# A change to a kernel

A Trainium2 kernel in raw Bass. Each change is traced through the code before it is run; then its result is given, and at the end why.

## The inputs

From the reference program:

~~~python
D_MODEL = 2048
BATCH = 1
SEQ = 256
DEPTH = 1
CHUNK = 64
N_META = 16
HEAD_DIM = 128
SB_HEADS = 8
FOX_HEADS = 8
SB_WIDTH = SB_HEADS * HEAD_DIM
FOX_WIDTH = FOX_HEADS * HEAD_DIM
MIX_WIDTH = SB_WIDTH + FOX_WIDTH
C_IN = 3 * SB_WIDTH + 4 * FOX_WIDTH + FOX_HEADS
Q_BLOCK = 128
PEER_HEADS = 8
PEER_TOPK = 16
N_KEYS = 128
N_EXPERTS = N_KEYS * N_KEYS
D_KEY = 256
PEER_BLOCK = 128
EPS = 1e-6
N_ATTN_HEADS = 8
ATTN_WIDTH = N_ATTN_HEADS * HEAD_DIM
MOBA_BLOCK = 256
MOBA_TOPK = 3
Q_CHUNK = 32
ROPE_THETA = 10000.0
SSM_WIDTH = D_MODEL // 2
SSM_GROUP = 16
SSM_GROUPS = SSM_WIDTH // SSM_GROUP
SSM_STATE = 64
FFN_HIDDEN = 5632
CONV_WIDTH = 3
N_BRANCHES = 2
N_MOD = 6
IN_WIDTH = 3 * ATTN_WIDTH + SSM_WIDTH + N_BRANCHES * D_MODEL
NEG_INF = -1e30
_drawn_inputs = setup_inputs
def setup_inputs(seed=0):
    out = dict(first_inputs(seed))
    for name, value in second_inputs(seed + 1).items():
        if name != "x":
            out[name + "_2"] = value
    return out
def setup_inputs(seed=0):
    import zlib
    import numpy as np
    out = dict(_drawn_inputs(seed))
    spreads = {}
    factors = {'fox_q_gain': 4.75,
     'fox_k_gain': 5.353,
     'sb_out_gain': 2.991,
     'fox_out_gain': 4.491,
     'norm_ffn': 2.714,
     'b_mod_2': 7.94,
     'norm1_g_2': 8.0,
     'q_norm_g_2': 8.0,
     'k_norm_g_2': 8.0,
     'ssm_lambda_re_2': 64.0,
     'ssm_lambda_im_2': 64.0,
     'ssm_log_dt_2': 64.0,
     'ssm_b_re_2': 64.0,
     'ssm_b_im_2': 64.0,
     'ssm_c_re_2': 64.0,
     'ssm_c_im_2': 64.0,
     'w_glu_2': 3.336,
     'b_glu_2': 196.793,
     'norm2_g_2': 8.0,
     'conv_b_2': 33.473}
    for name, (base, spread) in spreads.items():
        noise = np.random.default_rng([zlib.crc32(name.encode()), seed]).standard_normal(out[name].shape)
        drawn = base * np.exp(spread * noise) if base else spread * noise
        out[name] = __import__('jax').numpy.asarray(drawn.astype(out[name].dtype))
    for name, factor in factors.items():
        out[name] = (out[name] * factor).astype(out[name].dtype)
    return out
~~~

## The kernel

This version passes the check below. Parts that the changes do not touch are left out, as marked.

~~~python
from contextlib import ExitStack, contextmanager
import numpy as np
import concourse.bass as bass
from concourse import mybir
F32 = mybir.dt.float32
F32R = mybir.dt.float32r
BF16 = mybir.dt.bfloat16
I32 = mybir.dt.int32
U32 = mybir.dt.uint32
ALU = mybir.AluOpType
ACT = mybir.ActivationFunctionType
AX = mybir.AxisListType
P = 128
SEQ = 256
META = 16
KEYS = META + SEQ
D = 2048
KC = D // P
HEADS = 8
# ... lines 20 to 27 left out
N_SUB = 128
# ... lines 29 to 33 left out
MOD_RING = 4
# ... lines 35 to 46 left out
STREAM = [("w_in", 112), ("w_out", 32), ("w_query", 32), ("peer_u", 256), ("peer_v", 256), ("w_in_2", 128),
          ("w_glu", 8), ("w_attn_br", 16), ("w_ssm_br", 16), ("w_out_2", 32), ("w_up", 176), ("w_down", 88)]
FIRST = {}
_n = 0
for _name, _halves in STREAM:
    FIRST[_name] = _n
# ... lines 53 to 55 left out
class Steps:
    def __init__(self, eng, sem):
        self.eng, self.sem, self.done, self.turn = eng, sem, 0, 0
    def link(self, ins):
        ins.then_inc(self.sem, 1)
        self.done += 1
        self.eng.wait_ge(self.sem, self.turn + self.done)
    @contextmanager
    def loop(self, turns, links, first=0):
# ... lines 65 to 73 left out
def build(nc, d, out):
    ctx = ExitStack()
    with ctx:
        def sb(name, shape, dt=F32):
            return ctx.enter_context(nc.sbuf_tensor(name, shape, dt))
# ... lines 79 to 87 left out
        at_big = -(-nc.sbuf_base // 32) * 32
        big = sb("big", [P, 128 * SEQ])
        ident = sb("ident", [P, P])
# ... lines 91 to 95 left out
        swap = sb("swap", [P, P])
        ramp = sb("ramp", [P, SEQ])
        onecol = sb("onecol", [P, 63])
        at_causal = -(-nc.sbuf_base // 32) * 32
        causal = sb("causal", [P, 2, KEYS])
        vecs = sb("vecs", [P, 240])
# ... lines 102 to 110 stand in the diff
        posi = late[:, 352:608].bitcast(I32)
        lamp = late[:, 608:768].rearrange("p (a b) -> p a b", a=5)
# ... lines 113 to 118 stand in the diff
            n = 1
            for s in shape:
                n *= s
            assert start + n <= 128 * SEQ
            v = big[:, start:start + n]
            if len(shape) == 1:
# ... lines 125 to 143 left out
        fox_P, fox_PT, fox_vn = region(13056, 416), region(13472, 640), region(14112, 384)
        fox_sum, sb_sum = region(14496, SEQ), region(14752, SEQ)
# ... lines 146 to 151 stand in the diff
        modring_mid, modmid = region(16 * KEYS, 2, D), region(12544, D)
        ask_hi = nc.alloc_sbuf_tensor_at("ask_hi", [P, KC, SEQ], F32R, offset=at_big + 4 * 8448)
        ask_lo = nc.alloc_sbuf_tensor_at("ask_lo", [P, KC, SEQ], F32R, offset=at_big + 4 * 14592)
        fox_hi = nc.alloc_sbuf_tensor_at("fox_hi", [P, 8, SEQ], F32R, offset=at_big + 4 * 24320)
        fox_lo = nc.alloc_sbuf_tensor_at("fox_lo", [P, 8, SEQ], F32R, offset=at_big + 4 * 26368)
        hm = region(0, KC, SEQ)
        up_base = small_t[:, 0:2, :].rearrange("p a b -> p (a b)")
        ga = region(0, N_SUB, SEQ)
# ... lines 160 to 170 left out
        rows_bf = nc.alloc_sbuf_tensor_at("rows_bf", [P, 4, P], BF16, offset=at_rstd)
        rows_one = rows_bf[:, :, :]
        cols_three = [nc.alloc_sbuf_tensor_at(f"cols_three_{t}", [P, 3, P], BF16, offset=offset)
                      for t, offset in enumerate((at_causal, at_causal + 768, at_rstd + 4 * KEYS, at_late + 2048))]
        weight_parts = nc.alloc_sbuf_tensor_at("weight_parts", [P, 3, SEQ], BF16, offset=at_scrap)
# ... lines 176 to 181 stand in the diff
        lam_sin, lam_sinh = rstd[:, 1, 0:32], rstd[:, 1, 32:64]
        modring_late = region(0, MOD_RING, D)
# ... lines 184 to 217 left out
        x1_saved, x1_back, x0_again = sem("x1_saved"), sem("x1_back"), sem("x0_again")
# ... lines 219 to 241 left out
        decay_ready, decay_turned, decay_kept = (sem("decay_" + n) for n in "ready turned kept".split())
        head_sum = sem("head_sum")
        head_var = sem("head_var")
        head_rstd = sem("head_rstd")
        head_wide = sem("head_wide")
        qk_ready = sem("qk_ready")
        sb_z, sb_soft, sb_vt, sb_v, sb_log, sb_after, sb_logw, sb_expw, sb_out, sb_free, sb_squared, sb_added, sb_summed = (
            sem("sb_" + n) for n in "z soft vt v log after logw expw out free squared added summed".split())
# ... lines 250 to 252 left out
        ma_staged, ma_scores, ma_v, ma_max, ma_exp, ma_p, ma_pt, ma_ptc, ma_out = (
            sem("ma_" + n) for n in "staged scores v max exp p pt ptc out".split())
# ... lines 255 to 259 left out
        row_ready, best_ready, best_exp, picks_done, picks_turned, picks_ready = (
            sem("pk_" + n) for n in "row best exp done turned ready".split())
        cols_hot, rows_hot, gates_done, gates_used, gelu_used = (
            sem("g_" + n) for n in "cols rows done used gelu".split())
# ... lines 264 to 266 left out
        ang_ready, sin_ready, rot_sq, swapped, rot_done = (sem("r_" + n) for n in "ang sin sq swapped done".split())
# ... lines 268 to 300 left out
        def _(pool):
# ... lines 302 to 373 left out
            pool.wait_ge(stage_lo, N_SUB)
# ... lines 375 to 381 left out
        def _(pe):
# ... lines 383 to 386 left out
            def dense(name, chunk0, width, turns=None, inputs=None):
                first, n = turns or (0, dict(STREAM)[name] // 8)
# ... lines 389 to 398 left out
            def head_sums(of, width, bank):
                for i in range(4):
                    for q in range(4):
                        o = width - of[4 * i + q].shape[-1]
                        last = pe.matmul(PS[32 * q:32 * q + 32, bank, o:width], onecol[:, 31 - i:63 - i], of[4 * i + q],
# ... lines 404 to 415 stand in the diff
                if True:
                    for c in range(4):
                        pe.wait_ge(banks_free, g * 4 + (chunk0 + c + 1))
                        for half in range(2):
                            for kc in range(8):
# ... lines 421 to 427 left out
                                hi, lo = (hhi[:, half * 8:, o:], hlo[:, half * 8:, o:]) if halves is None else halves[half]
# ... lines 429 to 463 left out
            def spread(name, turns, first, staged):
                h0_ = FIRST[name]
                def body(g, opening):
                    for b in range(4):
                        pe.wait_ge(stage_lo, g * 4 + (staged + b + 1))
                        for half in range(2):
                            if opening and b == 0 and half == 1:
                                pe.wait_ge(banks_free, 4 + 336 + 2 * FC)
                            for m in range(8):
                                if m % 4 == 0:
                                    pe.wait_ge(lo_ready, g * 16 + 2 * (RING + h0_ + 2 * b + half) + m // 4 + 1)
                                mm = half * 8 + m
                                at_ = slice(m * P, (m + 1) * P)
                                last = three(PS[:, (mm // 2 + 4) % 8, (mm % 2) * SEQ:(mm % 2 + 1) * SEQ], whi[:, half, at_],
                                             wlo[:, half, at_], hhi[:, b % 2, META:], hlo[:, b % 2, META:],
                                             opening and b == 0 and mm % 2 == 0, False, skip_group_check=True)
                                if m % 4 == 3:
                                    last.then_inc(quarters_used, 1)
                if first:
# ... lines 483 to 491 stand in the diff
                        for half in range(2):
                            for q in range(2):
                                pe.wait_ge(lo_ready, g * 16 + 2 * (RING + h0_ + 2 * b + half) + q + 1)
                                for t in range(2):
                                    o_ = slice(META + t * P, META + (t + 1) * P)
                                    bank = PS[:, t * 4 + half * 2 + q, :]
                                    pe.matmul(bank, hhi[:, b % 2, o_], whi[:, half, quarter(q)], start=opens, stop=False, skip_group_check=True)
                                    pe.matmul(bank, hhi[:, b % 2, o_], wlo[:, half, quarter(q)], start=False, stop=False, skip_group_check=True)
# ... lines 500 to 508 stand in the diff
                                     start=True, stop=True)
# ... lines 510 to 517 left out
            pe.matmul(PS[:, 6, 0:KEYS], ones[:, :], rstd[:, 1, :], start=True, stop=True).then_inc(sums, 1)
            def fox_scores(h):
                pe.wait_ge(qk_ready, 2 * h + 2)
                pe.wait_ge(fa_ptc, 2 * h)
                for t in range(2):
# ... lines 523 to 529 stand in the diff
                for k in range(2):
                    pe.transpose(PS[:, 3, k * P:(k + 1) * P], fox_v[:, h, META + k * P:META + (k + 1) * P], ident[:, :])
                pe.transpose(PS[0:META, 3, 2 * P:3 * P], fox_v[:, h, 0:META], ident[:, :]).then_inc(fa_vt, 1)
# ... lines 533 to 547 left out
            def fox_square_sum():
                pe.wait_ge(fa_added, HEADS - 2)
                pe.matmul(PS[:, 4, SEQ:2 * SEQ], ones[:, :], fox_sum, start=True, stop=False)
                pe.wait_ge(fa_squared, HEADS)
# ... lines 552 to 580 left out
            def sb_square_sum():
                pe.wait_ge(sb_added, HEADS - 2)
                pe.matmul(PS[:, 7, SEQ:2 * SEQ], ones[:, :], sb_sum, start=True, stop=False)
                pe.wait_ge(sb_squared, HEADS)
                pe.matmul(PS[:, 7, SEQ:2 * SEQ], ones[:, :], sb_sq, start=False, stop=True).then_inc(sb_summed, 1)
            def beside_in(c):
# ... lines 587 to 591 left out
                if c == 7:
                    pe.wait_ge(decay_ready, 1)
                    for t in range(2):
                        last = pe.transpose(PS[:, 5, t * HEADS:(t + 1) * HEADS], sumf[:, META + t * P:META + (t + 1) * P],
                                            ident[0:HEADS, 0:HEADS])
                    last.then_inc(decay_turned, 1)
                if c == 16:
                    pe.wait_ge(banks_free, 4 + 16)
                    head_sums([sq16[:, 8 + n, :] if n < 8 else sq16[:, n - 8, META:] for n in range(16)], KEYS, 7)
# ... lines 601 to 608 stand in the diff
                        fox_values(h)
                    if c == f:
# ... lines 611 to 632 left out
            for n in range(KC):
                pe.wait_ge(banks_free, 56 + n + 1)
                for half in range(2):
                    hi, lo = (fox_hi, fox_lo) if half == 0 else (hhi[:, 0:8, META:], hlo[:, 0:8, META:])
# ... lines 637 to 668 left out
            for n in range(6):
                pe.transpose(PS[:, 4 + n // 4, (n % 4) * P:(n % 4 + 1) * P], sel[:, n % 3, n // 3, :],
                             ident[:, :]).then_inc(picks_turned, 1)
# ... lines 672 to 686 left out
            for k in range(4):
                pe.wait_ge(rows_hot, BESIDE + min(k + 1, 2))
                pe.wait_ge(cols_hot, BESIDE + k + 1)
# ... lines 690 to 697 stand in the diff
                    for t in range(2):
# ... lines 699 to 704 stand in the diff
            last.then_inc(sums, 1)
            pe.wait_ge(modw_used, N_MOD * KC + MOD_RING)
# ... lines 707 to 717 left out
            def read_out(n):
# ... lines 719 to 721 left out
                for k, (part, of) in enumerate(((0, ta), (2, tb), (1, q_), (1, p))):
                    for q in range(4):
                        last = pe.matmul(PS[32 * q:32 * q + 32, 6, 0:SEQ], cc[:, part, 4 * n + q, :], of[:, q, :],
                                         start=k == 0, stop=k == 3)
# ... lines 726 to 738 stand in the diff
                pe.wait_ge(qk_ready, 16 + r + 1)
# ... lines 740 to 833 left out
        def _(sc):
# ... lines 835 to 843 left out
            def copy_out(name, chunk0, tiles, at, dst, func, width):
                with sc.Fori(0, tiles // 4) as g:
                    for k in range(4):
                        split(g, FIRST[name] + 2 * at, 2 * k + 2)
                        sc.wait_ge(quarters_used, g * 16 + 2 * (PAIRS + FIRST[name] + 2 * (at + k + 1)))
                        f(dst(g * 4 + (at + k)), PS[:, k, 0:width], func).then_inc(banks_free, 1)
            def copy_squares(name, dst, squares_to, width, turns=(0, 4)):
                with sc.Fori(*turns) as g:
                    for k in range(4):
                        split(g, FIRST[name], 2 * k + 2)
# ... lines 854 to 861 stand in the diff
                    for k in range(4):
                        split(g, FIRST[name], 2 * k + 2)
            def split_input(n, src, base, group, o, shift=None):
                for k in range(src.shape[1] // group):
                    sc.wait_ge(in_f32, n + k + 1)
                    if shift is not None:
# ... lines 868 to 873 left out
            def spread_in(name, turns, of, staged, last, lead=0, of_lead=None, beside=None):
                def body(g, end, of, to=None):
                    for k in range(4):
                        if not (end and k == 3):
                            sc.wait_ge(quarters_used, g * 16 + 2 * (PAIRS + FIRST[name] + 2 * k))
                            f(hhi[:, (k + 1) % 2, META:], to if to is not None and k == 3 else of(g * 4 + (k + 1)),
                              ACT.Copy).then_inc(stage_hi, 1)
                        if not (end and last and k == 3):
                            split(g, FIRST[name], 2 * k + 2)
                if lead:
                    f(hhi[:, 0, META:], of_lead(0), ACT.Copy).then_inc(stage_hi, 1)
                    with sc.Fori(0, lead - 1) as g:
                        body(g, False, of_lead)
                    body(lead - 1, False, of_lead, of(4 * lead))
                    sc.wait_ge(stage_lo, 4 * lead)
                    sc.dma_start(x2[:, :, :], d["x1"]).then_inc(x1_back, 16)
                if beside is not None:
                    for g in range(lead, 9):
                        body(g, False, of)
                        beside(g)
                    lead = 9
                with sc.Fori(lead, turns - 1) as g:
                    body(g, False, of)
                body(turns - 1, True, of)
            def root(n):
                sc.wait_ge(var_ready, n)
                f(rstd[:, 0, :], rstd[:, 0, :], ACT.Sqrt).then_inc(rstd_ready, 1)
# ... lines 901 to 911 left out
            def split_quarter(m, q):
                if q == 0:
                    sc.wait_ge(raw_in[m % RING], 16 * (m // RING + 1))
                sc.wait_ge(quarters_used, 2 * m + q + 1)
                f(whi[:, m % PAIRS, quarter(q)], raw[:, m % RING, quarter(q)], ACT.Copy).then_inc(hi_ready, 1)
            def split_half(m):
                for q in range(2):
                    split_quarter(m, q)
            def beside_in(c):
                if c == 5:
                    sc.wait_ge(flog_in, 1)
                    s.link(f(logt, logf, ACT.Abs))
# ... lines 924 to 930 stand in the diff
                for h in range(HEADS):
# ... lines 932 to 968 left out
                if c == 49:
                    sc.wait_ge(mvar, 1)
                    f(rstd[:, 0, 0:SEQ], rstd[:, 0, 0:SEQ], ACT.Sqrt).then_inc(mrstd, 1)
                if c == 53:
# ... lines 973 to 975 left out
                    f(rstd[:, 1, 0:SEQ], rstd[:, 1, 0:SEQ], ACT.Sqrt).then_inc(mrstd, 1)
# ... lines 977 to 1029 left out
            def gelus(g, start, k):
                split(g, FIRST["peer_u"] + 2 * start, 2 * k + 2)
                sc.wait_ge(quarters_used, g * 16 + 2 * (PAIRS + FIRST["peer_u"] + 2 * (start + k + 1)))
                f(ga[:, g * 4 + (start + k), :], PS[:, k, 0:SEQ], ACT.Gelu).then_inc(banks_free, 1)
# ... lines 1034 to 1054 left out
            for c in range(GATED, N_SUB):
# ... lines 1056 to 1068 left out
                f(ga[:, c, 4 * b:], PS[:, c % 4, 4 * b:SEQ], ACT.Gelu).then_inc(banks_free, 1)
            sc.wait_ge(quarters_used, 2 * (PAIRS + FIRST["peer_v"]))
# ... lines 1071 to 1077 left out
            def state_steps(g):
# ... lines 1079 to 1086 left out
                elif g == 7:
                    sc.wait_ge(lam_b, 1)
# ... lines 1089 to 1102 stand in the diff
                if n >= 2 and at == 0:
                    sc.wait_ge(s5_x, n - 1)
# ... lines 1105 to 1157 left out
            for c in range(64):
                beside_in_2(c)
                for at in range(4):
# ... lines 1161 to 1167 stand in the diff
                if c == 48:
                    sc.wait_ge(s5_y, 8)
# ... lines 1170 to 1206 left out
            f(early[:, 0, :, SEQ:SEQ + 2], mod[:, 48:64].unsqueeze(2).to_broadcast([P, KC, 2]), ACT.Copy).then_inc(early_hi, 1)
# ... lines 1208 to 1266 left out
        def _(dv):
# ... lines 1268 to 1273 left out
            def split(g, first, n):
                for k in range(2):
                    m = first + n + k
                    for q in range(2):
                        dv.wait_ge(hi_ready, g * 16 + (2 * m + q + 1))
                        dv.tensor_tensor(wlo[:, m % PAIRS, quarter(q)], raw[:, m % RING, quarter(q)],
                                         whi[:, m % PAIRS, quarter(q)], ALU.subtract).then_inc(lo_ready, 1)
# ... lines 1281 to 1284 left out
            def split_input(n, src, base, group, o):
                for k in range(src.shape[1] // group):
                    dv.wait_ge(in_hi, n + k + 1)
                    where = slice(base + k * group, base + (k + 1) * group)
                    dv.tensor_tensor(hlo[:, where, o:], src[:, k * group:(k + 1) * group, :], hhi[:, where, o:],
                                     ALU.subtract).then_inc(in_ready, 1)
            def spread_in(name, turns, of, staged, last, lead=0, of_lead=None, beside=None):
                def body(g, end, of, to=None, beside=None):
                    for k in range(4):
                        if not (end and k == 3):
                            dv.wait_ge(stage_hi, g * 4 + (staged + k + 2))
                            dv.tensor_tensor(hlo[:, (k + 1) % 2, META:],
                                             to if to is not None and k == 3 else of(g * 4 + (k + 1)), hhi[:, (k + 1) % 2, META:],
                                             ALU.subtract).then_inc(stage_lo, 1)
                        if not (end and last and k == 3):
                            split(g, FIRST[name], 2 * k + 2)
                        if beside is not None:
                            beside(g, k)
                if lead:
                    dv.wait_ge(stage_hi, staged + 1)
                    dv.tensor_tensor(hlo[:, 0, META:], of_lead(0), hhi[:, 0, META:], ALU.subtract).then_inc(stage_lo, 1)
                    with dv.Fori(0, lead - 1) as g:
                        body(g, False, of_lead)
                    body(lead - 1, False, of_lead, of(4 * lead))
                if beside is not None:
                    for g in range(lead, turns - 1):
                        body(g, False, of, None, beside)
                else:
                    with dv.Fori(lead, turns - 1) as g:
                        body(g, False, of)
                body(turns - 1, True, of)
            def normalise(turn, width, x, h, group0, gain, shift=None, bank=7):
                o = KEYS - width
                dv.wait_ge(sums, turn)
                link(dv.tensor_scalar(rstd[:, 1, 0:width], PS[:, bank, 0:width], 1.0 / D, EPS, ALU.mult, ALU.add))
                dv.reciprocal(rstd[:, 0, 0:width], rstd[:, 1, 0:width]).then_inc(var_ready, 1)
                def first_split(k):
                    m, q = k // 2, k % 2
                    dv.wait_ge(hi_ready, 2 * m + q + 1)
                    dv.tensor_tensor(wlo[:, m, quarter(q)], raw[:, m, quarter(q)], whi[:, m, quarter(q)],
                                     ALU.subtract).then_inc(lo_ready, 1)
                if turn == 1:
                    first_split(0)
                dv.wait_ge(rstd_ready, turn)
                def low(k):
                    dv.wait_ge(in_hi, group0 + k + 1)
                    if shift is None:
                        dv.tensor_tensor(hlo[:, 4 * k:4 * k + 4, o:], h[:, 4 * k:4 * k + 4, :], hhi[:, 4 * k:4 * k + 4, o:],
                                         ALU.subtract).then_inc(in_ready, 1)
# ... lines 1334 to 1337 left out
                for k in range(4):
# ... lines 1339 to 1341 left out
                    if turn == 1 and k < 3:
                        first_split(k + 1)
                    if k > 0:
                        low(k - 1)
                low(3)
            def head_variance(turn, width, bank=4):
# ... lines 1348 to 1353 stand in the diff
            def reduce_angle(ang, num):
# ... lines 1355 to 1361 left out
            link(dv.memset(rstd[:, :, :], 1.0))
# ... lines 1363 to 1366 left out
            for n, one in enumerate((s5_gel, ma_free, ma_free, rot_done, act_ready)):
# ... lines 1368 to 1373 stand in the diff
            vec = lambda c: vecs[:, c:c + 1]
            dv.wait_ge(sums_by_four, 1)
            dv.tensor_scalar(rstd[:, 1, :], PS[:, 7, 0:KEYS], 1.0 / 32, None, ALU.mult).then_inc(sums_kept, 1)
            normalise(1, KEYS, x0, h0, 0, lambda c: vec(V_MIX + c), None, 6)
            dv.wait_ge(c_ready, 1)
            def accumulate(part, kc, acc, row):
# ... lines 1380 to 1386 left out
            def split_quarter(m, q):
                dv.wait_ge(hi_ready, 2 * m + q + 1)
                dv.tensor_tensor(wlo[:, m % PAIRS, quarter(q)], raw[:, m % RING, quarter(q)],
                                 whi[:, m % PAIRS, quarter(q)], ALU.subtract).then_inc(lo_ready, 1)
# ... lines 1391 to 1393 left out
            def one_variance(part, of):
                link(dv.tensor_scalar(rstd[:, part, 0:SEQ], of, 1.0 / 1024, EPS, ALU.mult, ALU.add))
                dv.reciprocal(rstd[:, part, 0:SEQ], rstd[:, part, 0:SEQ]).then_inc(mvar, 1)
            def fox_mask(h):
                first, second = fox_P[:, 0:META + P], fox_P[:, META + P:]
# ... lines 1399 to 1405 left out
            def fox_weigh(h):
                first, second = fox_P[:, 0:META + P], fox_P[:, META + P:]
# ... lines 1408 to 1423 left out
            def beside_in(c):
# ... lines 1425 to 1427 left out
                if c == 4:
                    dv.wait_ge(flog, 1)
                    dv.tensor_scalar(logf, PS[0:HEADS, 5, 0:KEYS], vecs[0:HEADS, V_BF:V_BF + 1], None, ALU.add).then_inc(flog_in, 1)
                    dv.tensor_scalar(vec(V_QG), vec(V_QG), SCALE, None, ALU.mult)
                if c == 6:
# ... lines 1433 to 1439 stand in the diff
                    link(dv.tensor_scalar(cap, seen, -1.0, None, ALU.add))
                    dv.tensor_scalar(cap, cap, 1e30, None, ALU.mult)
                if c == 9:
                    dv.memset(sb_k[:, :, KEYS:], 0.0)
# ... lines 1444 to 1449 stand in the diff
                    head_scale(2 * h + 1, 7, fox_k[:, h, :], vec(V_KG))
                for h in range(HEADS):
# ... lines 1452 to 1480 left out
                if c in (54, 55):
                    if c == 54:
                        dv.wait_ge(in_hi, SPLITS["h"] + 1)
                        dv.tensor_tensor(fox_lo[:, 0:4, :], fox_y[:, 0:4, :], fox_hi[:, 0:4, :], ALU.subtract).then_inc(in_ready, 1)
# ... lines 1485 to 1503 left out
            dv.tensor_tensor(fox_lo[:, 7, :], fox_y[:, 7, :], fox_hi[:, 7, :], ALU.subtract).then_inc(in_ready, 3)
            split_half(113)
            dv.wait_ge(x0_again, 16)
            def ask_low_tile(c):
                dv.wait_ge(ask_high, c + 1)
                dv.scalar_tensor_tensor(ask_lo[:, c, :], xT[:, c, META:], vec(V_FFN + c), ask_hi[:, c, :],
                                        ALU.mult, ALU.subtract).then_inc(ask_low, 1)
# ... lines 1511 to 1522 left out
            def low_tiles(k):
                dv.wait_ge(in_hi, SPLITS["merged"] + k + 1)
                tiles = slice(4 * k, 4 * k + 4)
                dv.tensor_tensor(hlo[:, tiles, META:], hm[:, tiles, :], hhi[:, tiles, META:], ALU.subtract).then_inc(in_ready, 1)
# ... lines 1527 to 1530 left out
            for c in range(KC):
                split_half(FIRST["w_query"] + 2 * c + 2)
                if c == 1:
                    dv.wait_ge(sums, 2)
                    link(dv.tensor_scalar(rstd[:, 1, 0:SEQ], PS[:, 7, 0:SEQ], 1.0 / D, EPS, ALU.mult, ALU.add))
                    dv.reciprocal(rstd[:, 0, 0:SEQ], rstd[:, 1, 0:SEQ]).then_inc(var_ready, 1)
# ... lines 1537 to 1552 left out
            def low(u, n):
# ... lines 1554 to 1650 left out
            def gate_late(c):
                n = 4 * (c - GATED)
                dv.wait_ge(gates_used, 4 + c - GATED)
                dv.tensor_tensor(ga[:, c, 0:n], ga[:, c, 0:n], late_gelu[:, 0:n], ALU.mult).then_inc(gelu_used, 1)
# ... lines 1655 to 1665 left out
            dv.wait_ge(quarters_used, 2 * (PAIRS + FIRST["peer_v"]))
# ... lines 1667 to 1685 left out
            def beside_values(g, k):
# ... lines 1687 to 1713 left out
                if 14 <= g < 30 and k < 3:
                    part, kc = divmod(3 * (g - 14) + k, KC)
                    acc, row = modlate[:, part, :], modring_late[:, kc % MOD_RING, :]
# ... lines 1717 to 1719 left out
                    if kc == 0:
                        i = dv.tensor_scalar(acc, row, small[:, 8:9], None, ALU.mult)
# ... lines 1722 to 1738 stand in the diff
            def coefficients(c):
                if c == 1:
# ... lines 1741 to 1751 left out
            def turns_left(n):
                sin, cos = s5_sin[n % 2], s5_cos[n % 2]
                dv.wait_ge(s5_raw, n + 1)
                dv.scalar_tensor_tensor(sin, cos, -ROUND, sin, ALU.add, ALU.subtract).then_inc(s5_angr, 1)
# ... lines 1756 to 1804 left out
            def head_scale_two(r):
                dv.wait_ge(head_wide, 16 + r + 1)
# ... lines 1807 to 1829 left out
            def weigh_heads(g):
# ... lines 1831 to 1833 left out
                dv.tensor_tensor(Pm, Pm, st[:, 12:16].unsqueeze(2).to_broadcast([P, 4, SEQ]), ALU.mult).then_inc(ma_p, 1)
# ... lines 1835 to 1837 left out
            def beside_in_2(c):
# ... lines 1839 to 1851 left out
                if c == 8:
                    dv.wait_ge(mod_summed, 20 + 6)
                    n = MOD_FIRST * KC
                    dv.tensor_tensor(mod[:, n:], PS[:, 7, 0:n], vecs[:, V_BMOD + n:V_BMOD + N_MOD * KC],
# ... lines 1856 to 1861 stand in the diff
                    output(7)
# ... lines 1863 to 1874 left out
                if c == 59:
                    dv.wait_ge(in_hi, SPLITS["h3"] + 1)
                    dv.tensor_tensor(ysl[:, :, :], p2[:, 24:32, :], ysh[:, :, :], ALU.subtract).then_inc(in_ready, 1)
# ... lines 1878 to 1890 left out
            for k in range(16):
# ... lines 1892 to 1897 left out
                if k in (6, 7):
                    part = slice(4 * (k - 6), 4 * (k - 6) + 4)
                    dv.wait_ge(in_hi, SPLITS["ya"] + k - 5)
                    dv.tensor_tensor(hlo[:, part, META:], p2[:, 24 + 4 * (k - 6):28 + 4 * (k - 6), :], hhi[:, part, META:],
                                     ALU.subtract).then_inc(in_ready, 1)
# ... lines 1903 to 1906 left out
            def merged_low(q):
                hi, lo = (t[:, 8 + 4 * q:12 + 4 * q, META:] if q < 2 else m[:, 4 * q - 8:4 * q - 4, :]
                          for t, m in ((hhi, mhi), (hlo, mlo)))
                dv.wait_ge(in_hi, SPLITS["ys"] + q + 1)
                dv.tensor_tensor(lo, h2b[:, 4 * q:4 * q + 4, :], hi, ALU.subtract).then_inc(in_ready, 1)
# ... lines 1912 to 1931 left out
            dv.tensor_tensor(early[:, 1, :, SEQ:SEQ + 2], mod[:, 48:64].unsqueeze(2).to_broadcast([P, KC, 2]),
                             early[:, 0, :, SEQ:SEQ + 2], ALU.subtract).then_inc(early_lo, 1)
            def early_low(c):
                dv.wait_ge(early_hi, c + 2)
                dv.scalar_tensor_tensor(early[:, 1, c, 0:SEQ], x2[:, c, :], gmod[:, c:c + 1], early[:, 0, c, 0:SEQ],
                                        ALU.mult, ALU.subtract).then_inc(early_lo, 1)
# ... lines 1938 to 1947 left out
            def scaled(n):
                dv.wait_ge(quarters_used, 2 * (PAIRS + FIRST["w_up"] + 2 * (n + 1)))
                dv.tensor_copy(up_base[:, n:n + 1], PS[:, n % 4, SEQ:SEQ + 1])
                dv.tensor_tensor(PS[:, n % 4, 0:SEQ], PS[:, n % 4, 0:SEQ], rstd[:, 0, 0:SEQ], ALU.mult).then_inc(up_scaled, 1)
# ... lines 1952 to 2038 left out
    half = P // 2
# ... lines 2040 to 2094 left out
~~~

## The check

Each version is built for the chip and then run in the instruction-level simulator with its race detector on. The run must end, and the outputs must be finite and agree with the reference within bounds. A version can fail by a data race, a semaphore race, a deadlock, NaN or inf, wrong values, a read of memory that it has not written, or a refusal by the build. The simulator fills memory that was never written with NaN and refuses most reads of bytes that still belong to an earlier tile. The race detector takes semaphore waits and drains, with what follows from them, as order. Queue order serves between TensorE's matmuls and transposes, except in the row-tile case below; on another engine it does not order a compute instruction's write after an earlier compute instruction's read, whatever the distance. It also counts as data races, when nothing orders them, two engines on one PSUM bank and 32-partition quadrant, reads included; two matmuls from different row tiles of one tiling mode into one bank and quadrant; and two Pool instructions in which different Q7 cores both read or both write the same 16 partitions, the cores being counted from each operand's start partition. A wait on an engine's compute instruction covers its earlier compute instructions. Most reads of SBUF or PSUM bytes last written under another tensor's name are refused, padding included.

## Change 1, to the kernel above

~~~diff
--- before.py
+++ after.py
@@ -102,9 +102,11 @@
         mod = sb("mod", [P, N_MOD * KC])
         gmod = sb("gmod", [P, KC])
         at_rstd = -(-nc.sbuf_base // 32) * 32
+        at_rstd_2 = -(-nc.sbuf_base // 32) * 32 + 4 * KEYS
         rstd = sb("rstd", [P, 2, KEYS])
         small = sb("small", [P, 44])
         at_late = -(-nc.sbuf_base // 32) * 32
+        at_late_2 = -(-nc.sbuf_base // 32) * 32
         late = sb("late", [P, 768])
         picked = late[:, :].rearrange("p (a b) -> p a b", a=3)
         convw = late[:, 0:352].rearrange("p (a b) -> p a b", a=4)
@@ -113,6 +115,7 @@
         at_small_t = -(-nc.sbuf_base // 32) * 32
         small_t = sb("small_t", [P, 10, 16])
         small2 = sb("small2", [P, 2, 32])
+        head_rows = sb("head_rows", [P, 24], F32R)
         idx = sb("idx", [P, 3, 16], U32)
         PS = ctx.enter_context(nc.psum_tensor("PS", [P, 8, 512], F32))
         def region(start, *shape):
@@ -146,6 +149,10 @@
         logf, logt, sumf, negf = (big[0:HEADS, 17408 + k * KEYS:17408 + (k + 1) * KEYS] for k in range(4))
         f_tok = region(18496, 2, HEADS)
         cap = region(18528, 416)
+        decay_hi, decay_lo = (nc.alloc_sbuf_tensor_at(f"decay_{n}", [HEADS, KEYS], F32R, offset=at_big + 4 * (17408 + k * KEYS))
+                              for k, n in enumerate(("hi", "lo")))
+        spread_hi, spread_lo = (nc.alloc_sbuf_tensor_at(f"spread_{n}", [P, KEYS], F32R, offset=at_big + 4 * (18944 + k * KEYS))
+                                for k, n in enumerate(("hi", "lo")))
         seen = late[:, 0:416]
         modacc = region(19968, MOD_EARLY, D)
         modring = region(24320, MOD_RING, D)
@@ -176,6 +183,8 @@
         late_gelu = nc.alloc_sbuf_tensor_at("late_gelu", [P, 240], F32, offset=at_small_t)
         rows_end = arena[:, 1088:3136].rearrange("p (b t i) -> p b t i", b=4, t=4)
         cols_end = arena[:, 5440:7488].rearrange("p (b t i) -> p b t i", b=4, t=4)
+        spread_hi_2 = nc.alloc_sbuf_tensor_at("spread_hi_2", [P, SEQ], F32R, offset=at_rstd_2)
+        spread_lo_2 = nc.alloc_sbuf_tensor_at("spread_lo_2", [P, SEQ], F32R, offset=at_late_2 + 4 * 352)
         p2 = region(0, 64, SEQ)
         B2 = 64 * SEQ
         lam_t = [rstd[:, 0, 32 * k:32 * k + 32] for k in range(4)]
@@ -404,12 +413,12 @@
                                          start=i == 0, stop=i == 3)
                 last.then_inc(head_sum, 1)
             def spread_of(n):
-                row = 32 * (n % 4) + n // 4
-                return ident[:, row:row + 1].to_broadcast([P, P])
-            def head_spread(n, bank, of):
-                pe.wait_ge(head_rstd, 1)
-                pe.matmul(PS[:, bank, 0:of.shape[-1]], spread_of(n), of,
-                          start=True, stop=True).then_inc(head_wide, 1)
+                return head_rows[:, n:n + 1].to_broadcast([P, P])
+            def head_spread(n, bank, first):
+                pe.wait_ge(head_rstd, 2)
+                out = PS[:, bank, 0:KEYS - first]
+                pe.matmul(out, spread_of(n), spread_hi[:, first:], start=True, stop=False)
+                pe.matmul(out, spread_of(n), spread_lo[:, first:], start=False, stop=True).then_inc(head_wide, 1)
             def dense_turn(name, chunk0, width, g, after=None, inputs=None, halves=None, shift=0, tiles=None):
                 h0_ = FIRST[name]
                 o = KEYS - width
@@ -483,9 +492,9 @@
                     body(0, True)
                 with pe.Fori(1 if first else 0, turns) as g:
                     body(g, False)
-            def spread_tokens(name, turns, staged):
+            def spread_tokens(name, turns, staged, closing):
                 h0_ = FIRST[name]
-                def body(g, opening):
+                def body(g, opening, after=None):
                     for b in range(4):
                         opens = opening and b == 0
                         pe.wait_ge(stage_lo, g * 4 + (staged + b + 1))
@@ -500,9 +509,12 @@
                                     last = pe.matmul(bank, hlo[:, b % 2, o_], whi[:, half, quarter(q)], start=False,
                                                      stop=False, skip_group_check=True)
                                 last.then_inc(quarters_used, 1)
+                                if after is not None and b == 3:
+                                    after(2 * half + q)
                 body(0, True)
-                with pe.Fori(1, turns) as g:
+                with pe.Fori(1, turns - 1) as g:
                     body(g, False)
+                body(turns - 1, False, closing)
             def sum_mod(acc, n0, n1, at, bank=6):
                 for n in range(n0, n1):
                     last = pe.matmul(PS[:, bank, at + n:at + n + 1], acc[:, n * P:(n + 1) * P], ones[:, 0:1],
@@ -523,7 +535,9 @@
                     n = META + P if t == 0 else KEYS
                     z = PS[:, 2, 0:n] if t == 0 else PS[:, 2, META + P:META + P + n]
                     pe.matmul(z, fox_q[:, h, META + t * P:META + (t + 1) * P], fox_k[:, h, 0:n], start=True, stop=False)
-                    last = pe.matmul(z, ident[0:HEADS, h:h + 1].to_broadcast([HEADS, P]), negf[:, 0:n], start=False, stop=True)
+                    row = head_rows[0:HEADS, 16 + h:17 + h].to_broadcast([HEADS, P])
+                    pe.matmul(z, row, decay_hi[:, 0:n], start=False, stop=False)
+                    last = pe.matmul(z, row, decay_lo[:, 0:n], start=False, stop=True)
                 last.then_inc(fa_scores, 1)
             def fox_values_turned(h):
                 pe.wait_ge(banks_free, 4 + 16 + h + 1)
@@ -601,8 +615,8 @@
                 if 18 <= c < 26:
                     h = c - 18
                     pe.wait_ge(qk_ready, 2 * h)
-                    head_spread(8 + h, 6, rstd[:, 0, META:KEYS])
-                    head_spread(h, 7, rstd[:, 0, 0:KEYS])
+                    head_spread(8 + h, 6, META)
+                    head_spread(h, 7, 0)
                 for h in range(HEADS):
                     f, b = FOX_AT + 3 * h, SB_AT + 3 * h
                     if c == f + 3:
@@ -690,8 +704,7 @@
                 pe.wait_ge(gates_used, BESIDE + k + 1)
                 gate_sums(4 + k, rows_end[:, k, :, :], cols_end[:, k, :, :])
             pe.wait_ge(gates_used, 4 + SEQ // 4)
-            spread_tokens("peer_v", N_SUB // 4, 0)
-            for q in range(4):
+            def turn_sums(q):
                 pe.wait_ge(acc_copied_a, q + 1)
                 pe.wait_ge(acc_copied_v, q + 1)
                 for c in range(4 * q, 4 * q + 4):
@@ -699,6 +712,12 @@
                         last = pe.transpose(PS[:, (c // 2 % 2) * 4 + q, (c % 2) * SEQ + t * P:(c % 2) * SEQ + (t + 1) * P],
                                             acc_t[:, t, c * P:(c + 1) * P], ident[:, :])
                 last.then_inc(acc_turned, 1)
+            def turn_sums_behind(done):
+                if done > 0:
+                    turn_sums(done - 1)
+                if done == 3:
+                    turn_sums(3)
+            spread_tokens("peer_v", N_SUB // 4, 0, turn_sums_behind)
             for c in range(KC):
                 pe.wait_ge(squares_pv, c // 4 + 1)
                 last = pe.matmul(PS[:, 0, 0:SEQ], ones[:, :], sqb[:, c, :], start=c == 0, stop=c == KC - 1)
@@ -726,13 +745,14 @@
                 last.then_inc(s5_y, 1)
             def spread_two(r):
                 if r == 0:
-                    pe.wait_ge(head_rstd, 2)
+                    pe.wait_ge(head_rstd, 4)
                 else:
                     pe.wait_ge(qk_ready, 16 + r)
                 for k in range(2):
                     n = QK_ROUNDS[r] + k
-                    last = pe.matmul(PS[:, 7, k * SEQ:(k + 1) * SEQ], spread_of(n),
-                                     rstd[:, 0, 0:SEQ], start=True, stop=True)
+                    out = PS[:, 7, k * SEQ:(k + 1) * SEQ]
+                    pe.matmul(out, spread_of(n), spread_hi_2[:, :], start=True, stop=False)
+                    last = pe.matmul(out, spread_of(n), spread_lo_2[:, :], start=False, stop=True)
                 last.then_inc(head_wide, 1)
             def swap_two(r):
                 pe.wait_ge(causal_again, 2)
@@ -854,8 +874,9 @@
                         sc.wait_ge(quarters_used, g * 16 + 2 * (PAIRS + FIRST[name] + 2 * (k + 1)))
                         f(dst(g * 4 + k), PS[:, k, 0:width], ACT.Copy)
                         f(squares_to(g * 4 + k), PS[:, k, 0:width], ACT.Square).then_inc(banks_free, 1)
-            def head_root(turn, width):
+            def head_root(turn, width, high):
                 sc.wait_ge(head_var, turn + 1)
+                f(high, rstd[:, 0, 0:width], ACT.Sqrt)
                 f(rstd[:, 0, 0:width], rstd[:, 0, 0:width], ACT.Sqrt).then_inc(head_rstd, 1)
             def split_only(name, tiles):
                 with sc.Fori(0, tiles // 4) as g:
@@ -924,7 +945,7 @@
                     s.link(f(logt, logt, ACT.Exp, scale=-1.0))
                     f(logt, logt, ACT.Ln, bias=1.0).then_inc(flog_ln, 1)
                 if c == 18:
-                    head_root(0, KEYS)
+                    head_root(0, KEYS, spread_hi[:, :])
                 if c == 34:
                     sc.wait_ge(modw_used, MOD_EARLY * KC + MOD_RING)
                     sc.dma_start(xT[:, :, :], d["x"]).then_inc(x0_again, 16)
@@ -1089,14 +1110,26 @@
                     f(lamp[:, 3, :], lamp[:, 3, :], ACT.Exp).then_inc(lam_c, 1)
                     f(lam_sin, lamp[:, 4, :], ACT.Sin).then_inc(lam_c, 1)
                     f(lam_sinh, lamp[:, 4, :], ACT.Sin, scale=0.5).then_inc(lam_c, 1)
-            spread_in("peer_v", N_SUB // 4, lambda j: ga[:, j - 16, :], 0, False, 4, lambda j: ga[:, j + 112, :], state_steps)
+            spread_in("peer_v", N_SUB // 4, lambda j: ga[:, j - 16, :], 0, True, 4, lambda j: ga[:, j + 112, :], state_steps)
             sc.wait_ge(modw_used, N_MOD * KC + MOD_RING)
-            for q in range(4):
+            def sums_out(q):
                 sc.wait_ge(quarters_used, 2 * (PAIRS + FIRST["w_in_2"]) - 3 + q)
                 f(acc_t[:, 0, q * 512:(q + 1) * 512], PS[:, q, :], ACT.Copy).then_inc(acc_copied_a, 1)
-            for q in range(4):
+            def square_four(q):
                 sc.wait_ge(x2_ready, q + 1)
                 f(sqb[:, 4 * q:4 * q + 4, :], x2[:, 4 * q:4 * q + 4, :], ACT.Square).then_inc(squares_pv, 1)
+            sums_out(0)
+            split_quarter(FIRST["w_in_2"], 0)
+            sums_out(1)
+            split_quarter(FIRST["w_in_2"], 1)
+            sums_out(2)
+            split_quarter(FIRST["w_in_2"] + 1, 0)
+            square_four(0)
+            sums_out(3)
+            split_quarter(FIRST["w_in_2"] + 1, 1)
+            square_four(1)
+            square_four(2)
+            square_four(3)
             root(3)
             split_input(SPLITS["h2"], h2b, 0, 4, META, lambda c: mod[:, c:c + 1])
             def turns(n, at):
@@ -1161,7 +1194,7 @@
                     split_quarter(FIRST["w_in_2"] + 2 * c + 2 + at // 2, at % 2)
                     between(c, at)
                 if c == 28:
-                    head_root(1, SEQ)
+                    head_root(1, SEQ, spread_hi_2[:, :])
                 sc.wait_ge(quarters_used, 2 * (PAIRS + FIRST["w_in_2"] + 2 * (c + 1)))
                 if c == 8:
                     sc.wait_ge(mod_summed, 20 + 6)
@@ -1348,6 +1381,9 @@
                 dv.wait_ge(head_sum, turn + 1)
                 link(dv.tensor_scalar(rstd[:, 1, 0:width], PS[:, bank, 0:width], 1.0 / P, EPS, ALU.mult, ALU.add))
                 dv.reciprocal(rstd[:, 0, 0:width], rstd[:, 1, 0:width]).then_inc(head_var, 1)
+            def head_low(turn, width, high, low):
+                dv.wait_ge(head_rstd, 2 * turn + 1)
+                dv.tensor_tensor(low, rstd[:, 0, 0:width], high, ALU.subtract).then_inc(head_rstd, 1)
             def head_scale(n, bank, of, gain):
                 dv.wait_ge(head_wide, n + 1)
                 dv.scalar_tensor_tensor(of, of, gain, PS[:, bank, 0:of.shape[-1]], ALU.mult, ALU.mult).then_inc(qk_ready, 1)
@@ -1368,6 +1404,8 @@
                 dv.memset(gmod[:, n:n + 1], 0.0).then_inc(one, 1)
             dv.memset(small[:, 29:30], 0.0).then_inc(consts_ready, 1)
             dv.wait_ge(consts_ready, 2)
+            dv.tensor_copy(head_rows[:, 0:16].rearrange("p (r q) -> p r q", q=4), ident[:, :].rearrange("p (q r) -> p r q", q=4)[:, 0:4, :])
+            dv.tensor_copy(head_rows[:, 16:24], ident[:, 0:HEADS])
             dv.wait_ge(vecs_in, 32)
             for g in range(4):
                 dv.wait_ge(x_in[g], 16)
@@ -1433,7 +1471,9 @@
                     dv.wait_ge(flog_ln, 1)
                     link(dv.scalar_tensor_tensor(logf, logf, 0.0, logt, ALU.min, ALU.subtract))
                     link(dv.tensor_tensor_scan(sumf, ones[0:HEADS, 0:1].to_broadcast([HEADS, KEYS]), logf, 0.0, ALU.mult, ALU.add))
-                    dv.tensor_scalar(negf, sumf, -1.0, None, ALU.mult).then_inc(decay_ready, 1)
+                    link(dv.tensor_scalar(negf, sumf, -1.0, None, ALU.mult))
+                    link(dv.tensor_copy(decay_hi[:, :], negf))
+                    dv.tensor_tensor(decay_lo[:, :], negf, decay_hi[:, :], ALU.subtract).then_inc(decay_ready, 1)
                 if c == 8:
                     dv.wait_ge(decay_turned, 1)
                     dv.tensor_copy(f_tok, PS[:, 5, 0:2 * HEADS].rearrange("p (a b) -> p a b", a=2))
@@ -1444,6 +1484,8 @@
                     link(dv.memset(sb_v_[:, :, KEYS:], 0.0))
                 if c == 17:
                     head_variance(0, KEYS, 7)
+                if c == 18:
+                    head_low(0, KEYS, spread_hi[:, :], spread_lo[:, :])
                 if 19 <= c < 27:
                     h = c - 19
                     head_scale(2 * h, 6, fox_q[:, h, META:], vec(V_QG))
@@ -1722,17 +1764,29 @@
                     else:
                         i = dv.scalar_tensor_tensor(acc, row, small[:, 8 + kc:9 + kc], acc, ALU.mult, ALU.add)
                     i.then_inc(modw_used, 1)
-            spread_in("peer_v", N_SUB // 4, lambda j: ga[:, j - 16, :], 0, False, 4, lambda j: ga[:, j + 112, :], beside_values)
-            for q in range(4):
+            spread_in("peer_v", N_SUB // 4, lambda j: ga[:, j - 16, :], 0, True, 4, lambda j: ga[:, j + 112, :], beside_values)
+            def sums_out(q):
                 dv.wait_ge(quarters_used, 2 * (PAIRS + FIRST["w_in_2"]) - 3 + q)
                 move(acc_t[:, 1, q * 512:(q + 1) * 512], PS[:, 4 + q, :]).then_inc(acc_copied_v, 1)
-            dv.wait_ge(x1_back, 16)
-            for q in range(4):
+            def add_four(q):
                 dv.wait_ge(acc_turned, q + 1)
                 for a in range(2):
                     part = x2[:, 4 * q + 2 * a:4 * q + 2 * a + 2, :]
                     i = dv.tensor_tensor(part, part, PS[:, 4 * a + q, :].rearrange("p (b t) -> p b t", b=2), ALU.add)
                 i.then_inc(x2_ready, 1)
+            sums_out(0)
+            split_quarter(FIRST["w_in_2"], 0)
+            sums_out(1)
+            split_quarter(FIRST["w_in_2"], 1)
+            dv.wait_ge(x1_back, 16)
+            add_four(0)
+            sums_out(2)
+            split_quarter(FIRST["w_in_2"] + 1, 0)
+            add_four(1)
+            sums_out(3)
+            add_four(2)
+            add_four(3)
+            split_quarter(FIRST["w_in_2"] + 1, 1)
             normalise(3, SEQ, x2, h2b, SPLITS["h2"], lambda c: gmod[:, c:c + 1], lambda c: mod[:, c:c + 1], 0)
             across = lambda v: v.unsqueeze(2).to_broadcast([P, 32, 32])
             cr, ci = cst[:, 0, :, :], cst[:, 1, :, :]
@@ -1856,6 +1910,8 @@
                                      ALU.add).then_inc(mod_added, 1)
                 if c == 28:
                     head_variance(1, SEQ, 7)
+                if c == 29:
+                    head_low(1, SEQ, spread_hi_2[:, :], spread_lo_2[:, :])
                 if c >= 31 and c % 2 == 1 and c < 47:
                     head_scale_two((c - 31) // 2)
                 if c == 47:
~~~

### Trace

1. Hunks in order.
 - Setup adds `at_rstd_2`, `at_late_2` and `head_rows` (24 F32R columns).
 - Aliases in big: `decay_hi/lo` at 17408 and 17680, `spread_hi/lo` at 18944 and 19216.
 - Aliases `spread_hi_2` on rstd row 1 and `spread_lo_2` on late[352:608].
 - PE: `head_spread` and `spread_two` become two F32R matmuls, with waits head_rstd 2 and 4. `fox_scores` uses decay_hi/lo. `spread_tokens` runs its last turn unrolled with `closing`, which turns the sums.
 - ACT: `head_root` writes `high` as well. The peer_v tail interleaves `sums_out`, `split_quarter` and `square_four`.
 - DVE: `head_low` is new, at c == 18 and c == 29. `head_rows` is filled early. The decay split is added. The peer_v tail is interleaved.

2. Do the aliases in big fit? `cap` covers 18528 to 18944. spread_hi covers 18944 to 19216 and spread_lo 19216 to 19488, and `modacc` starts at 19968. No printed region is overlapped. decay_hi lies exactly on logf and decay_lo on logt.

3. Is logf still needed when decay_hi is written? The order is `link(...logf...)`, `link(scan sumf)`, `link(negf)`, `link(tensor_copy(decay_hi, negf))`, then decay_lo with decay_ready. The scan that reads logf is linked, so it has completed. The instruction that reads logt is linked too. The decay_lo subtraction reads decay_hi after a link. PE transposes sumf (k = 2) and reads decay after `decay_ready`. These accesses are ordered by completions.

4. Is the `head_rows` column order right? "p (q r) -> p r q" with q=4 gives ident column 32q + r at place 4r + q. For n = 5 that is r = 1, q = 1, column 33. The old `row = 32 * (n % 4) + n // 4` also gives 33. Columns 16 to 23 hold ident[:, 0:8], matching `16 + h`. DVE reads ident behind `consts_ready` 2, and PE reads head_rows only after later DVE increments (decay_ready, head_rstd), which cover the earlier copies.

5. Operand rules of the new spread matmuls: stationary [128,128] by broadcast, moving F32R of 256 or 272 columns, output within one 512-word bank. With first = META the output is 256 columns and the input spread_hi[:, 16:] is 256. In `fox_scores`, start=True stays on the first matmul and stop=True moves to the third. These agree in shape.

6. head_rstd counts. Turn 0: ACT raises it to 1, DVE waits for 2*0+1 = 1 and raises it to 2, and PE waits for 2. Turn 1: ACT waits head_var 2, which DVE posts after its first `head_low`, and raises to 3. DVE waits 3 and raises to 4, and PE waits 4. The two incrementing engines strictly alternate, so no wait can be met by a different increment.

7. Now the inside of `head_root`:
 `f(high, rstd[:, 0, 0:width], ACT.Sqrt)`
 `f(rstd[:, 0, 0:width], rstd[:, 0, 0:width], ACT.Sqrt).then_inc(head_rstd, 1)`
 At turn 0, width 272, the first activation reads 272 words per partition of rstd row 0. The second writes the same 272 words. Does anything order that write after that read? The first instruction has no `then_inc`, so no semaphore can show its completion. Between them stands no wait and no drain. The only preceding wait, `head_var, turn + 1`, stands before both.

8. Could `f` itself carry a link? Its definition is left out, but `s.link(f(logt, logf, ACT.Abs))` wraps it explicitly where a completion wait is wanted, and `.then_inc` is attached by callers. So `f` returns a bare instruction. In `copy_squares` two bare calls in a row go to different destinations with a read-only PSUM source, so that pair needs no order.

9. Would ACT's queue order close it? The Trainium skill's PSUM page calls the ScalarE queue strict FIFO, but that describes dispatch. The check states that on an engine other than TensorE queue order does not order a write after an earlier read, whatever the distance. The read in the first activation and the write in the second are therefore an unordered pair on rstd row 0. The same pair occurs at turn 1 over 256 words. Before the change only the in-place activation existed, whose read and write belong to one instruction.

10. Turn 1 aliasing: `spread_hi_2` overwrites rstd[:, 1, 0:256]. DVE's reciprocal read that row and then incremented head_var, which ACT waits for. That cross-engine pair is ordered. `spread_lo_2` covers posi's 256 words; posi's readers are in lines left out, so this is not decided here.

11. peer_v tail. Let F = FIRST["w_in_2"]. The last turn's last four quarters bring quarters_used to 2(PAIRS+F)-3 through 2(PAIRS+F). `sums_out(0)` on both engines waits for the first of these. After done = 1 PE calls `turn_sums(0)`, which writes banks 0 and 4, exactly those copied. done = 2 gives `turn_sums(1)`, and done = 3 gives 2 and 3.

12. Is there a cycle in that tail? DVE's `add_four(0)` needs acc_turned 1, which needs only both copies of quarter 0. DVE's `sums_out(2)` needs PE's third quarter, which follows `turn_sums(0)` and `turn_sums(1)`, and those need copies 1 and 2 only, issued earlier. ACT's `square_four(0)` needs x2_ready 1, from `add_four(0)`. `turn_sums(3)` needs copies 4: DVE reaches its copy after `add_four(1)`, which needs acc_turned 2 only, and ACT after `square_four(0)`. With last=True the in-loop split at k = 3 is skipped, and the four `split_quarter` calls on halves F and F+1 replace it. No cycle appears.

13. Weighing. The decay, head-row and peer_v changes hold on the printed lines; posi's lifetime remains open but concerns the second layer. The pair in `head_root` is unordered on every schedule and is met first in the first layer, at c == 18. The values would probably be right, since the second activation trails the first, so the failure should be the race report itself. The forecast is a data race on rstd[:, 0, :] between ScalarE's two square roots.

Verdict before the run: it fails with a data race (chance of passing: 7 in 100).

### Result

The version read memory that it had not written, or went out of bounds.

~~~text
RuntimeError: Attempt to read data for sbuf tensor head_rows (id: 28) accessed memory that's potentially conflicting with
  - late_gelu_65 (line 183, 
~~~

## Trying a fix

The message, cut after "line 183,", refuses a read of head_rows because its bytes conflict with late_gelu. late_gelu starts at at_small_t and spans 240 words. small_t takes 160 and small2 64, so words 224 to 239 formerly fell on idx. The line `head_rows = sb("head_rows", [P, 24], F32R)` puts the new tensor there: its columns 0 to 15 lie under late_gelu. They are filled once at the start, late_gelu is used for the late gates, and `spread_two` then reads them in the second layer. A repair is to keep head_rows outside that span for the whole run; behind idx, it starts at word 272 and restores idx's place. Separately, the unordered square roots of steps 7 and 9 are linked.

~~~diff
--- before.py
+++ after.py
@@ -116,6 +116,6 @@
         small_t = sb("small_t", [P, 10, 16])
         small2 = sb("small2", [P, 2, 32])
+        idx = sb("idx", [P, 3, 16], U32)
         head_rows = sb("head_rows", [P, 24], F32R)
-        idx = sb("idx", [P, 3, 16], U32)
         PS = ctx.enter_context(nc.psum_tensor("PS", [P, 8, 512], F32))
         def region(start, *shape):
@@ -877,5 +877,5 @@
             def head_root(turn, width, high):
                 sc.wait_ge(head_var, turn + 1)
-                f(high, rstd[:, 0, 0:width], ACT.Sqrt)
+                s.link(f(high, rstd[:, 0, 0:width], ACT.Sqrt))
                 f(rstd[:, 0, 0:width], rstd[:, 0, 0:width], ACT.Sqrt).then_inc(head_rstd, 1)
             def split_only(name, tiles):
~~~

head_rows then covers words 272 to 295 from at_small_t, beyond the 240 of late_gelu, and the space total is unchanged. The link makes the first square root complete before the in-place one writes; head_rstd counts stay 1 to 4. Risks are the state of the step counter after left-out loops, a left-out alias reaching past idx, and posi's lifetime under spread_lo_2, none of which the printed lines settle. A pass is likelier than not. Chance of passing: 77 in 100.

The patched version passed the check.

The run confirms that `head_rows` behind `idx` ends the refused read, and that both hunks together pass; the patched version was not run on a chip. The move cures the fault. The link on the first square root is not shown to be needed: no run reported that pair. It adds order between the two square roots. Placing `head_rows` before `at_small_t` would likely serve too.

## Why change 1 failed

The rule is in the check: most reads of bytes last written under another tensor's name are refused. The lines that write `late_gelu` are not printed, and the cut message does not name the instruction that reads. That the refused read is the one in `spread_two` is inferred from the order of the printed uses. Before the change `idx` stood in that place; it is likely spared because its picks are finished by then, but its uses are not printed.

A chip would likely be harmed too (not run). Nothing printed restores the columns, so where gelu values land there, the spread of `rstd` would use them as stationary weights.

The trace in hindsight. Step 4 is true as far as it goes but stops short. It settled who fills `head_rows` ("DVE reads ident behind `consts_ready` 2") and stopped at the first read, assuming the columns survive until `spread_two`. Step 2 searched for overlaps only inside `big`, and its "No printed region is overlapped" is false even there: `ga = region(0, N_SUB, SEQ)` covers all of `big`, the new aliases included. Their lifetimes had to be compared; the passing run reported no fault from them. No step added up the tensors behind `at_small_t`, although the hunk that adds the `_2` aliases prints `late_gelu` with its size and offset. Step 13's "The decay, head-row and peer_v changes hold" is therefore false.

Step 12 has a slip that does not change its result: PE counts the third quarter before it calls `turn_sums(1)`, so that quarter follows only `turn_sums(0)`. Step 7 also says too much with "no semaphore can show its completion": a wait on `head_rstd` covers the first square root as well, but no such wait stands between the two.

Steps 9 and 13 forecast a certain race between the two square roots of `head_root`. The failing run reported a refused read instead, and the patched version links the pair, so its pass does not show that the race existed. Step 8 inferred from the callers that `f` adds no ordering, while its definition is not printed. That is too little for a certain forecast.

To carry over. When a long-lived tensor is inserted among existing declarations, add up in bytes every fixed-offset alias that runs over them, and compare the tensor's last read with the alias's writes, not only its first write.
